# Expert 0's first-64-row path spread over separate PSUM banks for ScalarE and VectorE, from the placement matmuls through the transposes to the two staging copies

A Trainium2 kernel in raw Bass, reviewed for correctness before it was run.

## The reference

~~~python
import math
import jax
import jax.numpy as jnp
from jax import lax
import numpy as np
D_MODEL = 1024
BATCH = 1
SEQ = 128
DEPTH = 1
DEC_BATCH = 1
DEC_SEQ = 256
PAST_LEN = 128
GRID_W = 64
D_SSM = 512
SSM_GROUP = 16
N_SSM_GROUPS = D_SSM // SSM_GROUP
SSM_STATE = 64
N_DIR = 2
D_GMLP = D_MODEL - D_SSM
GMLP_HEADS = 4
GMLP_HEAD_DIM = D_GMLP // GMLP_HEADS
CHUNK = 128
D_MIX = D_SSM + D_GMLP
D_IN = D_SSM + 2 * D_GMLP
N_EXPERTS = 16
N_EXPERT_GROUPS = 4
EXPERTS_PER_GROUP = N_EXPERTS // N_EXPERT_GROUPS
TOP_K = 2
D_EXPERT = 512
N_MOD = 6
EPS = 1e-6
DT_MIN = 1e-3
DT_MAX = 1e-1
kernel_name = "hybrid_s5_gmlp_grouped_moe_diffusion_step"
def _rmsnorm(x, w):
    xf = x.astype(jnp.float32)
    y = xf * lax.rsqrt(jnp.mean(xf * xf, axis=-1, keepdims=True) + EPS)
    return (y * w.astype(jnp.float32)).astype(x.dtype)
def _lin_combine(left, right):
    a_l, b_l = left
    a_r, b_r = right
    return a_r * a_l, a_r * b_l + b_r
def _scan_direction(ug, abar, bbar, cm, s0, reverse):
    L = ug.shape[1]
    bu = jnp.einsum('gnh,blgh->blgn', bbar, ug)
    first = L - 1 if reverse else 0
    last = 0 if reverse else L - 1
    bu = bu.at[:, first].add(abar[None] * s0)
    a = jnp.broadcast_to(abar, bu.shape)
    _, s = lax.associative_scan(_lin_combine, (a, bu), axis=1, reverse=reverse)
    y = jnp.real(jnp.einsum('ghn,blgn->blgh', cm, s))
    return y, s[:, last]
def _ssm_mixer(u, s0, a_re, a_im, log_dt, b_re, b_im, c_re, c_im, d, w_glu):
    bsz, L = u.shape[0], u.shape[1]
    f32 = jnp.float32
    A = lax.complex(a_re.astype(f32), a_im.astype(f32))
    dt = jnp.exp(log_dt.astype(f32))[..., None]
    abar = jnp.exp(A * dt)
    bbar = ((abar - 1.0) / A)[..., None] * lax.complex(b_re.astype(f32), b_im.astype(f32))
    cm = lax.complex(c_re.astype(f32), c_im.astype(f32))
    uf = u.astype(f32)
    ug = uf.reshape(bsz, L, N_SSM_GROUPS, SSM_GROUP).astype(jnp.complex64)
    y_f, s_f = _scan_direction(ug, abar[0], bbar[0], cm[0], s0[:, 0], False)
    y_b, s_b = _scan_direction(ug, abar[1], bbar[1], cm[1], s0[:, 1], True)
    y = (y_f + y_b).reshape(bsz, L, D_SSM) + d.astype(f32) * uf
    y = jax.nn.gelu(y)
    y = y * jax.nn.sigmoid(y @ w_glu.astype(f32))
    st = jnp.stack([s_f, s_b], axis=1)
    return y.astype(u.dtype), jnp.real(st), jnp.imag(st)
def _gmlp_mixer(u, v, ln_w, ln_b, w_s, b_s):
    bsz, L = u.shape[0], u.shape[1]
    vf = v.astype(jnp.float32)
    mu = jnp.mean(vf, axis=-1, keepdims=True)
    var = jnp.mean(jnp.square(vf - mu), axis=-1, keepdims=True)
    vn = ((vf - mu) * lax.rsqrt(var + EPS) * ln_w.astype(jnp.float32) + ln_b.astype(jnp.float32)).astype(u.dtype)
    vc = vn.reshape(bsz, L // CHUNK, CHUNK, GMLP_HEADS, GMLP_HEAD_DIM)
    s = jnp.einsum('hpq,bcqhd->bcphd', w_s, vc) + jnp.transpose(b_s)[None, None, :, :, None]
    return u * s.reshape(bsz, L, D_GMLP)
def _moe(h, router_w, router_b, w_gate, w_up, w_down):
    T = h.shape[0]
    scores = jax.nn.sigmoid((h @ router_w).astype(jnp.float32))
    sel = scores + router_b.astype(jnp.float32)
    grouped = sel.reshape(T, N_EXPERT_GROUPS, EXPERTS_PER_GROUP)
    gscore = lax.top_k(grouped, TOP_K)[0].sum(-1)
    g = jnp.argmax(gscore, axis=-1)
    in_group = jnp.take_along_axis(grouped, g[:, None, None], axis=1)[:, 0]
    _, loc = lax.top_k(in_group, TOP_K)
    expert = g[:, None] * EXPERTS_PER_GROUP + loc
    w = jnp.take_along_axis(scores, expert, axis=1)
    w = w / jnp.sum(w, axis=-1, keepdims=True)
    gates = jnp.sum(jax.nn.one_hot(expert, N_EXPERTS, dtype=jnp.float32) * w[..., None], axis=1)
    hg = jnp.einsum('td,edf->tef', h, w_gate)
    hu = jnp.einsum('td,edf->tef', h, w_up)
    act = jax.nn.silu(hg) * hu * gates[..., None].astype(h.dtype)
    return jnp.einsum('tef,efd->td', act, w_down)
def _layer(x, mod, s0, lp, router_w, router_b):
    shift1, scale1, gate1, shift2, scale2, gate2 = [m[:, None, :] for m in jnp.split(mod, N_MOD, axis=-1)]
    h = _rmsnorm(x, lp['norm1_w']) * (1.0 + scale1) + shift1
    z = h @ lp['w_in']
    u_ssm = z[..., :D_SSM]
    zg = jax.nn.gelu(z[..., D_SSM:])
    u_g, v_g = zg[..., :D_GMLP], zg[..., D_GMLP:]
    y_ssm, st_re, st_im = _ssm_mixer(u_ssm, s0, lp['a_re'], lp['a_im'], lp['log_dt'], lp['b_re'], lp['b_im'],
                                     lp['c_re'], lp['c_im'], lp['d'], lp['w_glu'])
    y_g = _gmlp_mixer(u_g, v_g, lp['ln_w'], lp['ln_b'], lp['w_s'], lp['b_s'])
    x = x + gate1 * (jnp.concatenate([y_ssm, y_g], axis=-1) @ lp['w_out'])
    h2 = _rmsnorm(x, lp['norm2_w']) * (1.0 + scale2) + shift2
    moe_out = _moe(h2.reshape(-1, D_MODEL), router_w, router_b, lp['w_gate'], lp['w_up'], lp['w_down'])
    x = x + gate2 * moe_out.reshape(x.shape)
    return x, st_re, st_im
def setup_inputs(seed: int = 0) -> dict:
    key = jax.random.key(seed)
    ks = jax.random.split(key, 32)
    f32 = jnp.float32
    nrm = lambda k, shape, s: jax.random.normal(k, shape, f32) * s
    n_idx = jnp.arange(SSM_STATE, dtype=f32)
    a_im_base = math.pi * n_idx
    return {
        "x_prompt": nrm(ks[0], (BATCH, SEQ, D_MODEL), 1.0),
        "x_sample": nrm(ks[1], (DEC_BATCH, DEC_SEQ, D_MODEL), 1.0),
        "c": nrm(ks[2], (DEC_BATCH, D_MODEL), 1.0),
        "state_ssm_re": nrm(ks[3], (DEC_BATCH, DEPTH, N_DIR, N_SSM_GROUPS, SSM_STATE), 0.1),
        "state_ssm_im": nrm(ks[4], (DEC_BATCH, DEPTH, N_DIR, N_SSM_GROUPS, SSM_STATE), 0.1),
        "c_ctx": nrm(ks[5], (D_MODEL,), 1.0),
        "norm1_w": 1.0 + nrm(ks[6], (DEPTH, D_MODEL), 0.02),
        "norm2_w": 1.0 + nrm(ks[7], (DEPTH, D_MODEL), 0.02),
        "w_mod": nrm(ks[8], (DEPTH, D_MODEL, N_MOD * D_MODEL), 0.5 * D_MODEL ** -0.5),
        "b_mod": nrm(ks[9], (DEPTH, N_MOD * D_MODEL), 0.02),
        "w_in": nrm(ks[10], (DEPTH, D_MODEL, D_IN), D_MODEL ** -0.5),
        "ssm_a_re": -0.5 + nrm(ks[11], (DEPTH, N_DIR, N_SSM_GROUPS, SSM_STATE), 0.01),
        "ssm_a_im": a_im_base + nrm(ks[12], (DEPTH, N_DIR, N_SSM_GROUPS, SSM_STATE), 0.01),
        "ssm_log_dt": jax.random.uniform(ks[13], (DEPTH, N_DIR, N_SSM_GROUPS), f32, math.log(DT_MIN), math.log(DT_MAX)),
        "ssm_b_re": nrm(ks[14], (DEPTH, N_DIR, N_SSM_GROUPS, SSM_STATE, SSM_GROUP), (0.5 / SSM_GROUP) ** 0.5),
        "ssm_b_im": nrm(ks[15], (DEPTH, N_DIR, N_SSM_GROUPS, SSM_STATE, SSM_GROUP), (0.5 / SSM_GROUP) ** 0.5),
        "ssm_c_re": nrm(ks[16], (DEPTH, N_DIR, N_SSM_GROUPS, SSM_GROUP, SSM_STATE), (0.5 / SSM_STATE) ** 0.5),
        "ssm_c_im": nrm(ks[17], (DEPTH, N_DIR, N_SSM_GROUPS, SSM_GROUP, SSM_STATE), (0.5 / SSM_STATE) ** 0.5),
        "ssm_d": nrm(ks[18], (DEPTH, D_SSM), 1.0),
        "w_glu": nrm(ks[19], (DEPTH, D_SSM, D_SSM), D_SSM ** -0.5),
        "gmlp_ln_w": 1.0 + nrm(ks[20], (DEPTH, D_GMLP), 0.02),
        "gmlp_ln_b": nrm(ks[21], (DEPTH, D_GMLP), 0.02),
        "gmlp_w_s": nrm(ks[22], (DEPTH, GMLP_HEADS, CHUNK, CHUNK), CHUNK ** -0.5),
        "gmlp_b_s": 1.0 + nrm(ks[23], (DEPTH, GMLP_HEADS, CHUNK), 0.02),
        "w_out": nrm(ks[24], (DEPTH, D_MIX, D_MODEL), D_MIX ** -0.5),
        "router_w": nrm(ks[25], (D_MODEL, N_EXPERTS), D_MODEL ** -0.5),
        "router_b": nrm(ks[26], (N_EXPERTS,), 0.01),
        "w_gate": nrm(ks[27], (DEPTH, N_EXPERTS, D_MODEL, D_EXPERT), D_MODEL ** -0.5),
        "w_up": nrm(ks[28], (DEPTH, N_EXPERTS, D_MODEL, D_EXPERT), D_MODEL ** -0.5),
        "w_down": nrm(ks[29], (DEPTH, N_EXPERTS, D_EXPERT, D_MODEL), D_EXPERT ** -0.5),
        "final_norm_w": 1.0 + nrm(ks[30], (D_MODEL,), 0.02),
    }
def reference(x_prompt, x_sample, c, state_ssm_re, state_ssm_im, c_ctx, norm1_w, norm2_w, w_mod, b_mod, w_in,
              ssm_a_re, ssm_a_im, ssm_log_dt, ssm_b_re, ssm_b_im, ssm_c_re, ssm_c_im, ssm_d, w_glu,
              gmlp_ln_w, gmlp_ln_b, gmlp_w_s, gmlp_b_s, w_out, router_w, router_b, w_gate, w_up, w_down,
              final_norm_w):
    f32 = jnp.float32
    bsz_p = x_prompt.shape[0]
    zero_state = lax.complex(jnp.zeros((bsz_p, N_DIR, N_SSM_GROUPS, SSM_STATE), f32),
                             jnp.zeros((bsz_p, N_DIR, N_SSM_GROUPS, SSM_STATE), f32))
    xp = x_prompt
    xs = x_sample
    new_re = []
    new_im = []
    for l in range(DEPTH):
        lp = {
            'norm1_w': norm1_w[l], 'norm2_w': norm2_w[l], 'w_in': w_in[l],
            'a_re': ssm_a_re[l], 'a_im': ssm_a_im[l], 'log_dt': ssm_log_dt[l],
            'b_re': ssm_b_re[l], 'b_im': ssm_b_im[l], 'c_re': ssm_c_re[l], 'c_im': ssm_c_im[l],
            'd': ssm_d[l], 'w_glu': w_glu[l], 'ln_w': gmlp_ln_w[l], 'ln_b': gmlp_ln_b[l],
            'w_s': gmlp_w_s[l], 'b_s': gmlp_b_s[l], 'w_out': w_out[l],
            'w_gate': w_gate[l], 'w_up': w_up[l], 'w_down': w_down[l],
        }
        mod_ctx = jax.nn.silu(c_ctx)[None, :] @ w_mod[l] + b_mod[l]
        xp, st_re, st_im = _layer(xp, mod_ctx, zero_state, lp, router_w, router_b)
        new_re.append(st_re)
        new_im.append(st_im)
        mod_lat = jax.nn.silu(c) @ w_mod[l] + b_mod[l]
        s0 = lax.complex(state_ssm_re[:, l].astype(f32), state_ssm_im[:, l].astype(f32))
        xs, _, _ = _layer(xs, mod_lat, s0, lp, router_w, router_b)
    y_prompt = _rmsnorm(xp, final_norm_w)
    y_sample = _rmsnorm(xs, final_norm_w)
    new_state_ssm_re = jnp.stack(new_re, axis=1)
    new_state_ssm_im = jnp.stack(new_im, axis=1)
    return (y_prompt, y_sample, new_state_ssm_re, new_state_ssm_im)
_drawn_inputs = setup_inputs
def setup_inputs(seed=0):
    import zlib
    import numpy as np
    out = dict(_drawn_inputs(seed))
    spreads = {}
    factors = {'state_ssm_re': 8.0,
     'state_ssm_im': 56.832,
     'norm1_w': 2.888,
     'ssm_a_re': 70.496,
     'ssm_c_re': 3.423,
     'ssm_c_im': 2.979,
     'gmlp_ln_w': 25.217,
     'gmlp_ln_b': 24.249,
     'gmlp_b_s': 21.552,
     'final_norm_w': 7.41,
     'norm2_w': 8.0,
     'router_b': 5.271}
    for name, (base, spread) in spreads.items():
        noise = np.random.default_rng([zlib.crc32(name.encode()), seed]).standard_normal(out[name].shape)
        drawn = base * np.exp(spread * noise) if base else spread * noise
        out[name] = jnp.asarray(drawn.astype(out[name].dtype))
    for name, factor in factors.items():
        out[name] = (out[name] * factor).astype(out[name].dtype)
    return out
~~~

## The kernel before

This version failed with a data race:

~~~text
PsumBankConflict: PSUM bank conflict (core 0): Activation READ(psum) and the earlier DVE READ(psum) both use PSUM bank 2, partitions 0-31, and nothing orders them: the earlier instruction is DVE instruction #425 and engine Activation is only synchronized with DVE instructions through #409. Two engines may not access one 2048-byte PSUM bank within the same 32-partition quadrant at the same time, reads included and whether or not their bytes overlap (here partitions 0-127 on DVE and 0-127 on Activation): the bank is one single-ported RAM per partition and the hardware does not arbitrate. On trn2 the NEFF runs to completion and NRT reports TRAINIUM_NC_ERROR_TYPE_PSUM_COLLISION (NRT_EXEC_COMPLETED_WITH_ERR, code 1004), a colliding read can return corrupted data and a colliding Activation or DVE write is mostly dropped; measured for every pairing of a PE write, an Activation read or write and a DVE read or write in one block, clean across quadrants and across banks. Order the two with a semaphore wait, or put them on different banks. (neuron-cc's scheduler fences such pairs, in a pass concourse does not run; Tile serializes the accesses to each PSUM bank.)
Prior Instruction I-5056 : DVE TensorCopy wait:S[first_ready]>=1 out=[dt.float32@arena_set+49664:[[52992, 128], [1, 256]]] in=[dt.float32@psum_set+1280:[[4096, 128], [1, 256]]]  update:S[first_held]++1
[cut]
~~~

Parts that the change does not touch are left out, as marked.

~~~python
from contextlib import ExitStack
import concourse.bass as bass
from concourse import mybir
F32 = mybir.dt.float32
I32 = mybir.dt.int32
U32 = mybir.dt.uint32
ALU = mybir.AluOpType
ACT = mybir.ActivationFunctionType
AX = mybir.AxisListType
P = 128
D = 1024
KD = D // P
DS = 512
NT = 3
CH = 4
NC = 97
TOK = NC * CH
T0 = [0, 132, 260]
GP = 16
Q = 2 * GP
ROWS = 98
LAT = 33
HEADS = 4
NE = 16
DE = 512
PAIRS = 2 * NT * P
HALF = 64
SORTED = PAIRS + 2 * P
READ = PAIRS + P + HALF
SETS = 3
PASSES = 6
OUT_BANK = (4, 5, 6, 7, 0, 1)
SORT_BANK = ((4, 5), (6, 7), (3, 5), (6, 7), (3, 5), (6, 7))
UNIT = 4096
EPS = 1e-6
PI = 3.141592653589793
BIG = 1.0e30
# ... lines 38 to 46 left out
def build(nc, io):
    ctx = ExitStack()
    with ctx:
        sems = {}
        def S(name):
            if name not in sems:
                sems[name] = ctx.enter_context(nc.semaphore(name))
            return sems[name]
        arena = ctx.enter_context(nc.sbuf_tensor("arena", [P, 9 * UNIT + 16128], F32))
        arena_base = nc.sbuf_base - (9 * UNIT + 16128) * 4
        n_i = ctx.enter_context(nc.sbuf_tensor("n_i", [P, NE], I32))
        off_i = ctx.enter_context(nc.sbuf_tensor("off_i", [P, NE], I32))
        last_i = ctx.enter_context(nc.sbuf_tensor("last_i", [P, NE], I32))
        pos_u = ctx.enter_context(nc.sbuf_tensor("pos_u", [P, 8], U32))
        wts = ctx.enter_context(nc.sbuf_tensor("wts", [P, 8], F32))
        src_u = ctx.enter_context(nc.sbuf_tensor("src_u", [P, 8], U32))
        psum = ctx.enter_context(nc.psum_tensor("psum", [P, 8, 512], F32))
# ... lines 64 to 78 left out
        F = 9 * UNIT
        X = view(F, NT, D)
        h1T = view(F + 3072, KD, TOK)
        yT = h1T
        U = view(F + 6176, GP, NC)
        L = view(F + 7728, GP, P)
# ... lines 85 to 89 left out
        BT = view(slot(7), 2, Q, 16)
# ... lines 91 to 94 left out
        CA = view(slot(3), 2, Q, P)
        BB = [view(slot(5), Q, P), view(slot(2), Q, P)]
        rawB = arena[0:64, slot(6):slot(6) + 2048]
        rawC = arena[0:64, F + 7728:F + 7728 + 2048]
        CT = view(F + 9776, 2, Q, 16)
# ... lines 100 to 103 left out
        V = view(slot(5), 2, 32, ROWS)
# ... lines 105 to 195 left out
        hsd = nc.dram_tensor("sorted_tokens", (SORTED, D), F32, kind="Internal").ap()
        modd = nc.dram_tensor("modulation_rows", (6, 2, D), F32, kind="Internal").ap()
        ysd = nc.dram_tensor("sorted_outputs", (SORTED, D), F32, kind="Internal").ap()
# ... lines 199 to 213 left out
        NPRE = 15
# ... lines 215 to 253 left out
        LAST = NE - 1
# ... lines 255 to 349 left out
        def _(pe):
# ... lines 351 to 354 left out
            pe.wait_ge(S("adt_done"), 1)
            tr(bank[6][:, 128:192], adrow[0:64, :], ident[0:64, 0:64]).then_inc(S("acol_ready"), 1)
            pe.wait_ge(S("cond_in"), 2 * 16)
            tr(bank[7][:, 0:16], vrows[0:16, :], ident[0:16, 0:16]).then_inc(S("cond_ready"), 1)
            pe.wait_ge(S("b_in"), 32)
            for h in range(16):
# ... lines 361 to 403 left out
            tr(bank[5][:, 0:96], vrows[0:96, :], ident[0:96, 0:96])
            tr(bank[5][:, 96:160], srow[0:64, :], ident[0:64, 0:64]).then_inc(S("vec_ready"), 1)
            first_modulation(2)
            first_modulation(3)
# ... lines 408 to 427 left out
            def z_columns(w, c, out):
                for k in range(KD):
                    last = mm(out, w[:, k, c * P:(c + 1) * P], h1T[:, k, :], start=(k == 0), stop=(k == KD - 1))
                return last
            pe.wait_ge(S("put"), 8)
            for n in range(16):
                if n >= 4:
                    pe.wait_ge(S("bt_copied_a") if n % 2 == 0 else S("bt_copied_v"), n // 2 - 1)
                for j in range(4):
                    ri, q = divmod(4 * n + j, Q)
                    last = tr(bank[4 + n % 4][:, j * P:(j + 1) * P], BB[ri][:, q, :], ident[:, :])
                last.then_inc(S("bt_ready"), 1)
            pe.wait_ge(S("u_done_a"), 1)
# ... lines 441 to 443 left out
            for n in range(16):
                if n >= 4:
                    pe.wait_ge(S("v_copied_a") if n % 2 == 0 else S("v_copied_v"), n // 2 - 1)
                for ri in range(2):
                    for j in range(2):
                        q = 2 * n + j
                        c = (2 * ri + j) * NC
                        last = mm(bank[n % 4][:, c:c + NC], Bt[:, ri, q, :], U[:, q % GP, :], start=True, stop=True)
                last.then_inc(S("v_ready"), 1)
            pe.wait_ge(S("put"), 16)
# ... lines 454 to 456 left out
            for s in range(4):
                def kernel_out(g, lo, hi):
                    return bank[6 + s // 2][32 * g:32 * g + 32, (s % 2) * 224 + lo:(s % 2) * 224 + hi]
                for d in range(2):
                    lo, hi, t = ((128, 224, 0), (0, 96, 32))[d]
                    for ri in range(2):
                        for g in range(4):
                            q = d * GP + 4 * s + g
                            mm(kernel_out(g, lo, hi), drive_in(ri, q), CA[:, ri, q, t:t + 96],
                               start=(ri == 0), stop=(ri == 1))
                for d in range(2):
                    for ri in range(2):
                        for g in range(4):
                            q = d * GP + 4 * s + g
                            mm(kernel_out(g, 96, 128), drive_in(ri, q), Cbd[:, ri, q, :],
                               start=(d == 0 and ri == 0), stop=False)
                for g in range(4):
                    last = mm(kernel_out(g, 96, 128), ident[0:32, 0:32], diagD[0:32, 4 * s + g, :],
                              start=False, stop=True)
            last.then_inc(S("lk_ready"), 1)
# ... lines 477 to 492 left out
            for t in range(NT):
# ... lines 494 to 496 left out
                for k in range(KD):
                    last = mm(bank[b][:, :], h1T[:, k, T0[t]:T0[t] + P], w[:, k, :],
                              start=(k == 0), stop=(k == KD - 1))
                last.then_inc(S("zv_ready") if t < 2 else S("unit_used"), 1)
# ... lines 501 to 503 left out
            for h in range(HEADS):
                last = tr(bank[4][:, h * P:(h + 1) * P], wsraw[:, h, :], ident[:, :])
            last.then_inc(S("ws_ready"), 1)
            pe.wait_ge(S("mrow_done"), 6)
            pe.wait_ge(S("lat_states"), 1)
            pe.wait_ge(S("ctx_states"), 1)
            for b in range(4):
                for c in range(4):
                    gp = 4 * c + b
                    out = bank[b][:, c * NC:(c + 1) * NC]
                    mm(out, L[:, gp, :], U[:, gp, :], start=True, stop=False)
                    for d in range(2):
                        for ri in range(2):
                            last = mm(out, CA[:, ri, d * GP + gp, :],
                                      V[:, d, ri * GP + gp, d:d + NC],
                                      start=False, stop=(d == 1 and ri == 1))
                last.then_inc(S("y_ready"), 1)
            pe.wait_ge(S("ws_copied"), 1)
            for t in range(NT):
                pe.wait_ge(S("vn_done"), t + 1)
                b = (7, 5, 6)[t]
                for h in range(HEADS):
                    last = mm(bank[b][:, h * P:(h + 1) * P], vn[:, t, h * P:(h + 1) * P], wsT[:, h, :],
                              start=True, stop=True)
                last.then_inc(S("spatial_ready"), 1)
            pe.wait_ge(S("fin_done"), 1)
            tr(bank[4][0:64, 0:P], fin.rearrange("p a b -> p (a b)"), ident[:, :]).then_inc(S("states_ready"), 1)
            pe.wait_ge(S("wglu_in"), 16)
            pe.wait_ge(S("g_done"), 16)
            for c in range(4):
                for k in range(4):
                    last = mm(bank[c][:, 0:TOK], wglu[:, k, c * P:(c + 1) * P], gT[:, k, :],
                              start=(k == 0), stop=(k == 3))
                last.then_inc(S("glu_ready"), 1)
            def out_part(t, h, k0):
                for k in range(k0, k0 + 4):
                    last = mm(bank[OUT_BANK[2 * t + h]][:, :], yT[:, k, T0[t]:T0[t] + P], wout[h][:, k, :],
                              start=(k == 4), stop=(k == 3))
                return last
# ... lines 543 to 551 left out
            def h2_columns(t, b):
                pe.wait_ge(S("h2_done"), t + 1)
                for h in range(2):
                    for k in range(4 * h, 4 * h + 4):
                        last = tr(bank[b + h][:, (k % 4) * P:(k % 4) * P + P], h2[:, t, k * P:(k + 1) * P], ident[:, :])
                    last.then_inc(S("h2t_ready"), 1)
            def route(t):
                pe.wait_ge(S("h2t_copied"), 2 * t + 2)
                for k in range(KD):
                    last = mm(bank[7][:, t * NE:(t + 1) * NE], h2T[:, k, t * P:(t + 1) * P], router_w[:, k, :],
                              start=(k == 0), stop=(k == KD - 1))
                return last
# ... lines 564 to 579 left out
            pe.wait_ge(S("tri_done"), 1)
            mm(bank[3][:, 0:NT * NE + NE + 1], tri[:, :], chosen_row, start=True, stop=False)
            pe.wait_ge(S("before_done"), 1)
            mm(bank[3][:, NE:NT * NE + NE + 1], ones[:, :], before, start=False, stop=True).then_inc(S("ranks_ready"), 1)
            def sorted_columns(t):
                pe.wait_ge(S(f"hs_in{t}"), 16)
                for h in range(2):
                    if t >= 2:
                        pe.wait_ge(S("hs_copied_a") if h == 0 else S("hs_copied_v"), t - 1)
                    for kk in range(4):
                        k = 4 * h + kk
                        last = tr(bank[SORT_BANK[t][h]][:, kk * P:(kk + 1) * P],
                                  hsr[:, t, :].rearrange("p (q k) -> p k q", k=KD)[:, k, :], ident[:, :])
                    last.then_inc(S("hs_ready"), 1)
            pe.wait_ge(S("exp_done"), 1)
            pe.wait_ge(S("mrow_done"), 8)
            def gate_up(j, at, fresh, side=0):
                gu = expert_weights(j)[0]
                pe.wait_ge(S("x_staged"), at + 1)
                if fresh is not None:
                    pe.wait_ge(S(f"gu_in{j}"), fresh * 32)
                for k in range(KD):
                    for t in range(2):
                        last = mm(bank[0][HALF * t:HALF * t + HALF, :], xs[:, side, k, :],
                                  gu[:, :, k, t * 256:t * 256 + 256], start=(k == 0), stop=(k == KD - 1))
                last.then_inc(S("gated"), 1)
            def down(j, fresh, turned, evacuated):
# ... lines 607 to 610 left out
                for s in range(2):
                    for t in range(2):
                        for h in range(2):
                            last = mm(bank[4][HALF * h:HALF * h + HALF, :],
                                      hiddenT[:, s * P + t * HALF:s * P + t * HALF + HALF],
                                      dn[:, 2 * t + s, h * 512:h * 512 + 512],
                                      start=(s == 0 and t == 0), stop=(s == 1 and t == 1))
                last.then_inc(S("downed"), 1)
            def transposes(at):
                pe.wait_ge(S("multiplied"), at + 1)
                for s in range(2):
                    last = tr(bank[2][:, s * P:s * P + P], hidden[:, s * P:s * P + P], ident[:, :])
                last.then_inc(S("crossed"), 1)
            def skipped(e, done):
                pe.wait_ge(S("gated"), turn(done, e))
                pe.wait_ge(S("crossed"), turn(done, e))
                pe.wait_ge(S("downed"), turn(done, e))
                pe.sem_inc(S("gated"), PASSES - done)
                pe.sem_inc(S("crossed"), PASSES - done)
                pe.sem_inc(S("downed"), PASSES - done)
            def other_sorted_columns():
                pe.wait_ge(S("late_copied"), 2)
                for t in range(1, 6):
                    sorted_columns(t)
                pe.wait_ge(S("hs_copied_a"), 6)
                pe.wait_ge(S("hs_copied_v"), 6)
            def expert_rest(j, e, use, is_first=False):
                n = pe.value_load(n_i[0:1, bass.ds(e, 1)], min_val=0, max_val=NT * P)
                with pe.If(n > HALF):
                    gate_up(j, turn(1, e), None, 1)
                    down(j, use + 1, turn(1, e), turn(0, e))
                    transposes(turn(1, e))
                    if is_first:
                        other_sorted_columns()
                    with pe.If(n > P):
                        gate_up(j, turn(2, e), None)
                        down(j, use + 1, turn(2, e), turn(1, e))
                        transposes(turn(2, e))
                        with pe.If(n > P + HALF):
                            with pe.Fori(3, PASSES) as q:
                                gate_up(j, q + turn(0, e), None)
                                down(j, use + 1, q + turn(0, e), q + turn(0, e) + -1)
                                transposes(q + turn(0, e))
                        with pe.Else():
                            skipped(e, 3)
                    with pe.Else():
                        skipped(e, 2)
                with pe.Else():
                    if is_first:
                        other_sorted_columns()
                    skipped(e, 1)
            pe.sem_inc(S("downed"), 1)
            pe.wait_ge(S("placed"), 1)
            for t in range(NT):
                for h in range(2):
                    last = mm(bank[2][HALF * h:HALF * h + HALF, :], places[:, t, :],
                              h2[:, t, :].rearrange("p (q k) -> p k q", k=KD)[:, 4 * h:4 * h + 4, :],
                              start=(t == 0), stop=(t == NT - 1))
            last.then_inc(S("first_ready"), 1)
            pe.wait_ge(S("first_held"), 2)
            for kk in range(4):
                last = tr(bank[1][:, kk * P:kk * P + P], first_rows[:, kk * P:kk * P + P], ident[:, :])
            last.then_inc(S("first_sorted"), 1)
            pe.wait_ge(S("first_staged"), 1)
            gate_up(0, 0, 1)
            sorted_columns(0)
            pe.wait_ge(S("onehots_done"), 1)
            for i in range(2 * NT):
                last = tr(bank[1 + 2 * (i // 4)][:, (i % 4) * P:(i % 4) * P + P], onehots[:, i // NT, i % NT, :],
                          ident[:, :])
            last.then_inc(S("late_ready"), 1)
            transposes(0)
            pe.wait_ge(S("int_done"), 1)
            def three_experts(i):
                for j in range(SETS):
                    e = i * SETS + j
                    expert_rest(j, e, i, is_first=(isinstance(e, int) and e == 0))
                    if j == 2:
                        down(j, i + 1, turn(PASSES, e), turn(PASSES - 1, e))
                    gate_up((j + 1) % SETS, turn(0, e + 1), i + (j + 1) // SETS + 1)
                    if j < 2:
                        down(j, i + 1, turn(PASSES, e), turn(PASSES - 1, e))
                    transposes(turn(0, e + 1))
            three_experts(0)
            with pe.Fori(1, 5) as i:
                three_experts(i)
            expert_rest(0, LAST, 5)
            down(0, 6, turn(PASSES, LAST), turn(PASSES - 1, LAST))
            pe.wait_ge(S("late_copied"), 2)
            for t in range(NT):
                for part, ready in ((0, "held_scaled"), (1, "last_scaled")):
                    pe.wait_ge(S(ready), min(t, 1) + 1)
                    for h in range(2):
                        half = slice(HALF * h, HALF * h + HALF)
                        last = mm(late_bank(t)[:, h, :], late_T[half, part, t, :],
                                  late_y[half, part, min(t, 1), :], start=(part == 0), stop=(part == 1))
                last.then_inc(S("late_added"), 1)
        @block.scalar
        def _(act):
            A = nc.scalar.activation
            a = Steps(act, S("act_own"))
            for i, name in enumerate(("ssm_a_re", "ssm_a_im")):
                act.dma_start(arow[32 * i:32 * i + 32, :],
                              io[name][0].rearrange("d (g t) n -> (d g) (t n)", t=2)).then_inc(S("a_in"), 16)
# ... lines 715 to 738 left out
            for t in range(NT):
                A(xn[:, t, :], X[:, t, :], ACT.Copy, scale=st[:, 6 + t:7 + t]).then_inc(S("xn_done"), 1)
            def put(i):
                if i == 0:
# ... lines 743 to 750 left out
                for g in range(2):
                    c = 2 * sign + g
                    last = A(out[:, :, 16 * g:16 * g + 16], made[i % 4], ACT.Copy, scale=side[:, c:c + 1])
                last.then_inc(S("put"), 1)
            for i in range(4):
                put(i)
            act.wait_ge(S("unit_used"), 4)
            for t in range(2):
                last = A(mrow1[:, t * D:t * D + 512], bank[4][32 * t:32 * t + 2, :], ACT.Copy)
            last.then_inc(S("mod_a_rows"), 1)
            act.wait_ge(S("aff1_done"), 1)
# ... lines 762 to 772 left out
            for n in range(0, 16, 2):
                b, t = divmod(n // 2, CH)
                last = A(chunk_dst(t, b), chunk_src(t, b), ACT.Copy)
                if n == 14:
                    last.then_inc(S("u_done_a"), 1)
                act.wait_ge(S("bt_ready"), n + 1)
                ri, q = divmod(4 * n, Q)
                A(Bt[:, ri, q:q + 4, :], bank[4 + n % 4][:, :].rearrange("p (a b) -> p a b", a=4),
                  ACT.Copy).then_inc(S("bt_copied_a"), 1)
            for n in range(0, 16, 2):
                act.wait_ge(S("v_ready"), n + 1)
# ... lines 784 to 786 left out
                for ri in range(2):
                    last = A(V[:, dr, ri * GP + g0:ri * GP + g0 + 2, 1 - dr:1 - dr + NC],
                             bank[n % 4][:, 2 * ri * NC:2 * ri * NC + 2 * NC].rearrange("p (g j) -> p g j", g=2),
                             ACT.Copy)
                last.then_inc(S("v_copied_a"), 1)
            def kernel_row(ti):
                for g in range(4):
                    last = A(L.rearrange("p (b h x) c -> p b h x c", b=2, h=2)[32 * ti:32 * ti + 32, :, :, g, :],
                             psum[32 * g:32 * g + 32, 6:8, 0:448].rearrange("p b (h c) -> p b h c", h=2)[
                                 :, :, :, 96 - 32 * ti:224 - 32 * ti], ACT.Copy)
                return last
            act.wait_ge(S("lk_ready"), 1)
# ... lines 799 to 806 left out
            def row_half(i):
# ... lines 808 to 813 left out
                for t in range(4):
                    last = A(mrow[:, c + t * P:c + t * P + P], bank[b][32 * t:32 * t + 2, 0:P], ACT.Copy)
                last.then_inc(S("mrow_done"), 1)
                if i % 2 == 1:
# ... lines 818 to 829 left out
            act.wait_ge(S("ws_ready"), 1)
            A(wsT.rearrange("p a b -> p (a b)"), bank[4][:, :], ACT.Copy).then_inc(S("ws_copied"), 1)
            ln_root()
            for m in (2, 4, 3):
# ... lines 834 to 842 left out
                          modd[2].rearrange("s d -> (s d)").partition_broadcast(P)).then_inc(S("g1_in"), 16)
            for c in range(4):
                act.wait_ge(S("glu_ready"), c + 1)
                A(sgm[:, c, :], bank[c][:, 0:TOK], ACT.Sigmoid).then_inc(S("sgm_done"), 1)
            act.wait_ge(S("yt_done"), 4)
            for i, m in enumerate((4, 3)):
                act.wait_ge(S(f"modd_in{m}"), 16)
                act.dma_start(abrows[:, i].rearrange("p a b -> p (a b)"),
                              modd[m].rearrange("s d -> (s d)").partition_broadcast(P)).then_inc(S("ab_in"), 16)
                if i == 0:
                    act.dma_start(n2rows, io["norm2_w"][0].partition_broadcast(P)).then_inc(S("ab_in"), 16)
            A(warm[:, 1:2], epsc[:, :], ACT.Sqrt)
            def square(t):
                act.wait_ge(S("x1_done"), 2 * t + 2)
                a(A(h2[:, t, :], X[:, t, :], ACT.Square, accum_out=st[:, t:t + 1]))
                a.settle()
                A(st[:, 3 + t:4 + t], st[:, t:t + 1], ACT.Sqrt, bias=epsc[:, 0:1],
                  scale=1.0 / D).then_inc(S("root2_done"), 1)
            def h2_copy(n):
                act.wait_ge(S("h2t_ready"), n + 1)
                if n == 0:
                    act.wait_ge(S("wo_ready"), 6)
                t, h = divmod(n, 2)
                A(h2T[:, 4 * h:4 * h + 4, t * P:(t + 1) * P],
                  bank[(2, 4, 2)[t] + h][:, :].rearrange("p (a b) -> p a b", a=4),
                  ACT.Copy).then_inc(S("h2t_copied"), 1)
            square(0)
            square(1)
            h2_copy(0)
            h2_copy(1)
            square(2)
            h2_copy(2)
            h2_copy(3)
            row_half(6)
            h2_copy(4)
            act.wait_ge(S("logits_ready"), 1)
            A(r1.rearrange("p a b -> p (a b)"), bank[7][:, 0:NT * NE], ACT.Exp, scale=-1.0).then_inc(S("exp_done"), 1)
            row_half(7)
            A(warm[:, 0:1], epsc[:, :], ACT.Silu)
            act.wait_ge(S("first_ready"), 1)
            A(first_rows[:, 0:256], bank[2][:, 0:256], ACT.Copy).then_inc(S("first_held"), 1)
            act.wait_ge(S("first_sorted"), 1)
            A(xs[:, 0, 0:4, :], bank[1][:, :].rearrange("p (k h j) -> p h k j", k=4, h=2)[:, 0],
              ACT.Copy).then_inc(S("first_staged"), 1)
            def gate(at):
                act.wait_ge(S("gated"), at + 1)
                A(sg[:, :], bank[0][:, 0:256], ACT.Silu).then_inc(S("silued"), 1)
            def sorted_copy(t):
                act.wait_ge(S("hs_ready"), 2 * t + 1)
                A(hTs[:, 0:4, t * P:(t + 1) * P], bank[SORT_BANK[t][0]][:, :].rearrange("p (a b) -> p a b", a=4),
                  ACT.Copy).then_inc(S("hs_copied_a"), 1)
            gate(0)
            sorted_copy(0)
            act.wait_ge(S("late_ready"), 1)
            for i in range(2):
                n = 4 - 2 * i
                A(late_T.rearrange("p a t c -> p (a t c)")[:, 512 * i:512 * i + n * P], bank[1 + 2 * i][:, 0:n * P],
                  ACT.Copy).then_inc(S("late_copied"), 1)
            act.wait_ge(S("int_done"), 1)
            act.sem_inc(S("evacuated"), 1)
            act.sem_inc(S("written"), 32)
            act.wait_ge(S("pad_sent"), 48)
            def evacuate(y, downed, before, row):
                act.wait_ge(S("downed"), downed + 1)
                A(ystage[:, y, :], bank[4][:, :], ACT.Copy).then_inc(S("evacuated"), 1)
                act.wait_ge(S("evacuated"), before + 2)
                act.wait_ge(S("written"), before * 32 + 32)
                for h in range(2):
                    act.dma_start(ysd[bass.ds(row, HALF), h * 512:h * 512 + 512],
                                  ystage[HALF * h:HALF * h + HALF, y, :]).then_inc(S("written"), 16)
            def skipped(e, done):
                act.wait_ge(S("silued"), turn(done, e))
                act.wait_ge(S("evacuated"), turn(done, e))
                act.sem_inc(S("silued"), PASSES - done)
                act.sem_inc(S("evacuated"), PASSES - done)
                act.sem_inc(S("written"), 32 * (PASSES - done))
            def expert_rest(e, y, is_first=False):
                n = act.value_load(n_i[0:1, bass.ds(e, 1)], min_val=0, max_val=NT * P)
                A(warm[:, 0:1], epsc[:, :], ACT.Silu)
                with act.If(n > HALF):
                    start = act.value_load(off_i[0:1, bass.ds(e, 1)], min_val=0, max_val=PAIRS - HALF)
                    gate(turn(1, e))
                    evacuate(2, turn(1, e), turn(0, e), start)
                    if is_first:
                        for t in range(1, 6):
                            sorted_copy(t)
# ... lines 929 to 962 left out
            def weigh(t, k):
                act.wait_ge(S(f"picked_in{t}"), 32)
                A(picked[:, t, k, :], picked[:, t, k, :], ACT.Copy,
                  scale=wts[:, 3 * k + t:3 * k + t + 1]).then_inc(S("weighed"), 1)
            def hold(q):
# ... lines 968 to 970 left out
                else:
                    act.wait_ge(S("late_written"), 32 * q)
                A(ystage[:, 0, :], bank[4][:, :], ACT.Copy).then_inc(S("evacuated"), 1)
            def send(q, row):
                act.wait_ge(S("evacuated"), turn(q, LAST) + 2)
# ... lines 976 to 1033 left out
        def _(dve):
            V_ = nc.vector
# ... lines 1036 to 1246 left out
            def second_norm(t):
                dve.wait_ge(S("root2_done"), t + 1)
                v(V_.reciprocal(st[:, 6 + t:7 + t], st[:, 3 + t:4 + t]))
                if t == 0:
                    dve.wait_ge(S("ab_in"), 48)
                    dve.wait_ge(S("a2_done"), 1)
                v(stt(h2[:, t, :], X[:, t, :], st[:, 6 + t:7 + t], abrows[:, 0, min(t, 1), :], ALU.mult, ALU.mult))
                tt(h2[:, t, :], h2[:, t, :], abrows[:, 1, min(t, 1), :], ALU.add).then_inc(S("h2_done"), 1)
            for n in range(3):
                add_out(n)
# ... lines 1257 to 1312 left out
            for t in range(NT):
                d(ts(places[:, t, :], count_row, spot[:, t:t + 1], None, ALU.is_equal))
            d.settle()
            for t in range(NT):
                last = stt(places[:, t, :], count_row, spot[:, 3 + t:4 + t], places[:, t, :], ALU.is_equal, ALU.add)
            last.then_inc(S("placed"), 1)
            d(cp(n_i[:, :], cnt))
# ... lines 1320 to 1339 left out
            def stage_x(row, side=0):
                cp(xs[:, side], hTs[:, :, bass.ds(row, HALF)]).then_inc(S("x_staged"), 1)
            def multiply(at):
                dve.wait_ge(S("silued"), at + 1)
# ... lines 1344 to 1346 left out
                cp(hiddenT[:, :], bank[2][:, 0:256]).then_inc(S("turned"), 1)
            def skipped(e, done):
                dve.wait_ge(S("x_staged"), turn(max(done, 2), e))
                dve.wait_ge(S("multiplied"), turn(done, e))
                dve.wait_ge(S("turned"), turn(done, e))
                dve.sem_inc(S("x_staged"), PASSES - max(done, 2))
                dve.sem_inc(S("multiplied"), PASSES - done)
                dve.sem_inc(S("turned"), PASSES - done)
            def other_sorted_copies():
                for t in range(1, 6):
                    sorted_copy(t)
                dve.wait_ge(S("hs_copied_a"), 6)
                dve.wait_ge(S("hs_copied_v"), 6)
                dve.wait_ge(S("pad_done"), 1)
            def expert_rest(e, is_first=False):
                n = dve.value_load(n_i[0:1, bass.ds(e, 1)], min_val=0, max_val=NT * P)
                with dve.If(n > HALF):
                    turn_over(turn(1, e))
                    multiply(turn(1, e))
                    if is_first:
                        other_sorted_copies()
                    with dve.If(n > P):
                        s1 = dve.value_load(off_i[0:1, bass.ds(e, 1)], min_val=0, max_val=PAIRS - P)
                        stage_x(s1 + P)
                        turn_over(turn(2, e))
                        multiply(turn(2, e))
                        with dve.If(n > P + HALF):
                            s2 = dve.value_load(off_i[0:1, bass.ds(e, 1)], min_val=0, max_val=PAIRS - P - HALF)
                            for q in range(3, PASSES):
                                stage_x(s2 + q * HALF)
                                turn_over(turn(q, e))
                                multiply(turn(q, e))
                        with dve.Else():
                            skipped(e, 3)
                    with dve.Else():
                        skipped(e, 2)
                with dve.Else():
                    if is_first:
                        other_sorted_copies()
                    skipped(e, 1)
            dve.sem_inc(S("turned"), 1)
            dve.wait_ge(S("first_ready"), 1)
            cp(first_rows[:, 256:512], bank[2][:, 256:512]).then_inc(S("first_held"), 1)
            dve.wait_ge(S("first_sorted"), 1)
            cp(xs[:, 0, 4:8, :], bank[1][:, :].rearrange("p (k h j) -> p h k j", k=4, h=2)[:, 1]
               ).then_inc(S("x_staged"), 1)
            pos, start, from_held = g1.rearrange(flat)[:, 0:6], r2[:, 1, LAST:LAST + 1], r2[:, 0, 0:1]
            held_w, last_w, held_at = (g.rearrange(flat)[:, 0:6] for g in (g2, g3, g4))
            last_at = sel[:, 2, 0:6]
            v(stt(from_held, start, -float(HALF), off[:, LAST:LAST + 1], ALU.add, ALU.max))
            d(ts(held_at, pos, from_held, None, ALU.subtract))
            v(ts(held_w, pos, from_held, None, ALU.is_ge))
            d(ts(last_w, pos, start, None, ALU.is_ge))
            v(stt(mk[:, 0, 0:6], held_w, float(PAIRS), pos, ALU.mult, ALU.max))
            d(cp(src_u[:, 0:6], mk[:, 0, 0:6]))
            d(tt(held_w, held_w, wts[:, 0:6], ALU.mult))
            v(tt(last_w, last_w, wts[:, 0:6], ALU.mult))
            d(ts(last_at, pos, start, None, ALU.subtract))
            d(tt(wts[:, 0:6], wts[:, 0:6], held_w, ALU.subtract))
            v(tt(held_w, held_w, last_w, ALU.subtract))
            dve.wait_ge(S("tri_done"), 3)
            counts = count_row.unsqueeze(1).broadcast_to([P, 2, HALF])
            for part, at, weight in ((0, held_at, held_w), (1, last_at, last_w)):
                for t in range(NT):
                    o = onehots[:, part, t, :].rearrange("p (h j) -> p h j", h=2)
                    second = tri[:, :].rearrange("p (h j) -> p h j", h=2)
                    d(ts(o, counts, at[:, t:t + 1], weight[:, t:t + 1], ALU.is_equal, ALU.mult))
                    v(ts(second, counts, at[:, 3 + t:4 + t], weight[:, 3 + t:4 + t], ALU.is_equal, ALU.mult))
                    v(tt(o, o, second, ALU.add))
            dve.sem_inc(S("onehots_done"), 1)
            multiply(0)
            sorted_copy(0)
            dve.wait_ge(S("hs_copied_a"), 1)
            dve.wait_ge(S("hs_copied_v"), 1)
            stage_x(HALF, 1)
            def to_next(e):
                nxt = dve.value_load(off_i[0:1, bass.ds(e + 1, 1)], min_val=0, max_val=PAIRS)
                stage_x(nxt)
                turn_over(turn(PASSES, e))
                stage_x(nxt + HALF, 1)
                multiply(turn(0, e + 1))
            expert_rest(0, is_first=True)
            to_next(0)
            with dve.Fori(1, NE - 1) as e:
                expert_rest(e)
                to_next(e)
            def join(t):
                n = 3 * t
# ... lines 1435 to 1441 left out
            def skip_last(done):
                dve.wait_ge(S("x_staged"), turn(max(done, 2), LAST))
                dve.wait_ge(S("multiplied"), turn(done, LAST))
                dve.wait_ge(S("turned"), turn(done, LAST))
                dve.sem_inc(S("x_staged"), PASSES - max(done, 2))
                dve.sem_inc(S("multiplied"), PASSES - done)
                dve.sem_inc(S("turned"), PASSES - done)
# ... lines 1449 to 1504 left out
        def _(pool):
            G = nc.gpsimd
            p = Steps(pool, S("pool_own"))
            def w(ins):
                p(ins)
                p.settle()
            w(G.memset(ident[:, :], 0.0))
            G.affine_select(out=ident[:, :], in_=ident[:, :], compare_op=ALU.not_equal, fill=1.0, base=0,
                            pattern=[[-1, P]], channel_multiplier=1).then_inc(S("ident_ready"), 1)
            for i, name in enumerate(("state_ssm_re", "state_ssm_im")):
# ... lines 1515 to 1529 left out
            p(G.tensor_copy(Bbd[:, GP:Q, :], BB[0][:, GP:Q, 0:32]))
            p(G.tensor_tensor(diagD[0:32], ident[0:32, 0:32].unsqueeze(1).broadcast_to([32, GP, 32]),
                            vecT[0:32, 80:96].unsqueeze(2).broadcast_to([32, GP, 32]), ALU.mult))
            pool.wait_ge(S("raw_copied"), 4)
# ... lines 1534 to 1572 left out
            for i in range(3):
                pool.dma_start(ysd[PAIRS + (i - 1) * P:PAIRS + i * P, :], h2[:, 0, :]).then_inc(S("pad_sent"), 16)
            pool.wait_ge(S("routed"), 1)
            for k in range(2):
                for t in range(NT):
                    pool.indirect_dma_start(
                        out=hsd, out_offset=bass.IndirectOffsetOnAxis(ap=pos_u[:, 3 * k + t:3 * k + t + 1], axis=0),
                        in_=h2[:, t, :], in_offset=None).then_inc(S("tok_sent"), 16)
            G.memset(hTs[:, :, PAIRS:READ], 0.0).then_inc(S("pad_done"), 1)
            pool.wait_ge(S("written"), 32 * (turn(0, LAST) + 1))
# ... lines 1583 to 1594 left out
IN_NAMES = ["x_prompt", "x_sample", "c", "state_ssm_re", "state_ssm_im", "c_ctx", "norm1_w", "norm2_w", "w_mod",
# ... lines 1596 to 1598 left out
OUTS = [("out_p", (1, 128, 1024)), ("out_s", (1, 256, 1024)), ("out_re", (1, 1, 2, 32, 64)),
        ("out_im", (1, 1, 2, 32, 64))]
def kernel(**inputs):
# ... lines 1602 to 1606 left out
    for name in IN_NAMES:
        a = np.ascontiguousarray(inputs[name])
        arrays[f"in_{name}"] = a
        io[name] = nc.dram_tensor(f"in_{name}", a.shape, mybir.dt.from_np(a.dtype), kind="ExternalInput").ap()
    for name, shape in OUTS:
        io[name] = nc.dram_tensor(name, shape, F32, kind="ExternalOutput").ap()
# ... lines 1613 to 1616 left out
~~~

## The change

The first 64 sorted rows are built on chip by one-hot matmuls and transposed straight into `xs`, so expert 0 need not wait for the DRAM round trip. ScalarE and VectorE each evacuate half of the result, and previously both halves lay in one bank. Now each engine gets its own bank: 2 and 3 for the placed rows, 1 and 0 for their transposes. The order of the columns in `first_rows` and `xs` is meant to stay the same.

~~~diff
--- before.py
+++ after.py
@@ -661,16 +661,18 @@
                     skipped(e, 1)
             pe.sem_inc(S("downed"), 1)
             pe.wait_ge(S("placed"), 1)
             for t in range(NT):
-                for h in range(2):
-                    last = mm(bank[2][HALF * h:HALF * h + HALF, :], places[:, t, :],
-                              h2[:, t, :].rearrange("p (q k) -> p k q", k=KD)[:, 4 * h:4 * h + 4, :],
-                              start=(t == 0), stop=(t == NT - 1))
+                for b in range(2):
+                    for h in range(2):
+                        k = 4 * h + 2 * b
+                        last = mm(bank[2 + b][HALF * h:HALF * h + HALF, 0:256], places[:, t, :],
+                                  h2[:, t, :].rearrange("p (q k) -> p k q", k=KD)[:, k:k + 2, :],
+                                  start=(t == 0), stop=(t == NT - 1))
             last.then_inc(S("first_ready"), 1)
             pe.wait_ge(S("first_held"), 2)
             for kk in range(4):
-                last = tr(bank[1][:, kk * P:kk * P + P], first_rows[:, kk * P:kk * P + P], ident[:, :])
+                last = tr(bank[1 - kk // 2][:, kk % 2 * P:kk % 2 * P + P], first_rows[:, kk * P:kk * P + P], ident[:, :])
             last.then_inc(S("first_sorted"), 1)
             pe.wait_ge(S("first_staged"), 1)
             gate_up(0, 0, 1)
             sorted_columns(0)
@@ -881,10 +883,10 @@
             A(warm[:, 0:1], epsc[:, :], ACT.Silu)
             act.wait_ge(S("first_ready"), 1)
             A(first_rows[:, 0:256], bank[2][:, 0:256], ACT.Copy).then_inc(S("first_held"), 1)
             act.wait_ge(S("first_sorted"), 1)
-            A(xs[:, 0, 0:4, :], bank[1][:, :].rearrange("p (k h j) -> p h k j", k=4, h=2)[:, 0],
-              ACT.Copy).then_inc(S("first_staged"), 1)
+            A(xs[:, 0].rearrange("p (h k) j -> p h k j", h=2)[:, :, 0:2, :],
+              bank[1][:, 0:256].rearrange("p (k h j) -> p h k j", k=2, h=2), ACT.Copy).then_inc(S("first_staged"), 1)
             def gate(at):
                 act.wait_ge(S("gated"), at + 1)
                 A(sg[:, :], bank[0][:, 0:256], ACT.Silu).then_inc(S("silued"), 1)
             def sorted_copy(t):
@@ -1385,12 +1387,12 @@
                         other_sorted_copies()
                     skipped(e, 1)
             dve.sem_inc(S("turned"), 1)
             dve.wait_ge(S("first_ready"), 1)
-            cp(first_rows[:, 256:512], bank[2][:, 256:512]).then_inc(S("first_held"), 1)
+            cp(first_rows[:, 256:512], bank[3][:, 0:256]).then_inc(S("first_held"), 1)
             dve.wait_ge(S("first_sorted"), 1)
-            cp(xs[:, 0, 4:8, :], bank[1][:, :].rearrange("p (k h j) -> p h k j", k=4, h=2)[:, 1]
-               ).then_inc(S("x_staged"), 1)
+            cp(xs[:, 0].rearrange("p (h k) j -> p h k j", h=2)[:, :, 2:4, :],
+               bank[0][:, 0:256].rearrange("p (k h j) -> p h k j", k=2, h=2)).then_inc(S("x_staged"), 1)
             pos, start, from_held = g1.rearrange(flat)[:, 0:6], r2[:, 1, LAST:LAST + 1], r2[:, 0, 0:1]
             held_w, last_w, held_at = (g.rearrange(flat)[:, 0:6] for g in (g2, g3, g4))
             last_at = sel[:, 2, 0:6]
             v(stt(from_held, start, -float(HALF), off[:, LAST:LAST + 1], ALU.add, ALU.max))
~~~

## The check

The check is the build for the chip, then a run in the instruction-level simulator with its race detector on. The run must end, and the outputs must be finite and agree with the reference within bounds. The ways it can end:

A. it passes
B. a data race: two accesses to the same memory (SBUF, PSUM or DRAM) that nothing orders, a PSUM bank conflict among them
C. a semaphore race: a wait that different increments can meet, or an increment or clear that is not ordered with a wait and can change what the wait sees
D. deadlock or hang: instructions wait on each other for ever, whether the build finds the cycle, the simulator stops, or the run times out
E. NaN or inf turns up in an output or on the way
F. wrong values: finite, but they differ from the reference by more than the check allows
G. a read of memory that was never written or still holds another tile's data, or an access out of bounds
H. the build refuses the kernel: no space, an operand or instruction that the hardware rules do not allow, or a check of the builder such as low-precision accumulation
I. the chip stops the program with an error

## The review, before the run

**Layout of the placed rows.** The matmul puts `k = 4 * h + 2 * b` and the next `k` into `bank[2 + b]`, partitions 64h to 64h+63, columns 0:256. With kk = 2b + j, `first_rows` column kk·128 + q at row 64h + r still holds feature chunk 4h + kk. This is the old layout.

**Layout of the transposes.** `bank[1 - kk // 2]` with `kk % 2 * P` puts kk 0,1 in bank 1 and kk 2,3 in bank 0. Both copies view 256 columns as (k=2, h=2, j=64). They write `xs` chunks 4h+0..1 (ScalarE) and 4h+2..3 (VectorE). All eight chunks are covered once, and every column read has been written. The patterns have three free dimensions, as `kernel_row` already uses on ScalarE.

**Accumulation.** Each bank and half has one group over t, with `start=(t == 0)`. The two h halves lie in different quadrants and the two b groups in different banks, so no start clears another group's bits. Safe.

**ScalarE against VectorE.** The reported pair is gone: ScalarE reads bank 2 and VectorE reads bank 3. The second pair, which shared bank 1, is gone too: ScalarE reads bank 1 and VectorE reads bank 0.

**Bank 0 reuse.** `gate_up(0, 0, 1)` overwrites bank 0. It waits for `x_staged` >= 1, which VectorE's bank 0 copy raises. Earlier readers are covered by `mrow_done` >= 8, and by `placed` for the `add_out` reads.

**Banks 1, 2 and 3 afterwards.** The late transposes write banks 1 and 3 after `first_staged`, `first_held` >= 2 and `onehots_done`. `transposes(0)` writes bank 2 after `first_held`. Safe.

**Counts.** `first_held` gets one increment from each engine against a wait for 2. `first_ready`, `first_sorted`, `first_staged` and `x_staged` keep their old counts. No new wait cycle appears.

**Bank 3 before the new write: least trusted.** Bank 3 holds the routing result, `bank[3][:, 0:NT * NE + NE + 1]`: 48 rank columns plus 17 more that look like the expert totals. The new placement matmuls write columns 0:256 of that bank on all 128 partitions. The only order against VectorE is `pe.wait_ge(S("placed"), 1)`.

VectorE raises `placed` on the last `places` operation, and the next line is `d(cp(n_i[:, :], cnt))`. The earlier error report supports this gap. ScalarE, after `first_ready`, was synchronized with VectorE only through #409, while the `first_rows` copy was #425. The integer copies therefore fall in the unordered stretch.

If `cnt` (or `off`) is a view of bank 3, the PE write and that VectorE read are unordered on one bank and quadrant, and the counts may be overwritten. The Trainium skill page on PSUM says such accesses must be guarded by bank and quadrant, whatever the addresses.

Before the change the next bank 3 write came after `onehots_done`, which follows every late read, so the old code would have hidden this. The definition of `cnt` is not shown. Producing NE + 1 columns by matmul suggests a scan that reads PSUM directly, with a leading zero column. A small SBUF copy would make the change clean.

**Numerics.** One-hot matmuls over `h2` do the same arithmetic as before; only the output bank differs.

If `cnt` is in SBUF, the remaining risk is code further on that the earlier stop kept from being reached.

Chances: A 38%, B 49%, C 2%, D 3%, E 1%, F 4%, G 1%, H 2%, I 0%.

Forecast: B.

## The result

The version failed with a data race.

~~~text
PsumBankConflict: PSUM bank conflict (core 0): PE WRITE(psum) and the earlier DVE READ(psum) both use PSUM bank 3, partitions 0-31, and nothing orders them: the earlier instruction is DVE instruction #414 and engine PE is only synchronized with DVE instructions through #409. Two engines may not access one 2048-byte PSUM bank within the same 32-partition quadrant at the same time, reads included and whether or not their bytes overlap (here partitions 0-127 on DVE and 0-63 on PE): the bank is one single-ported RAM per partition and the hardware does not arbitrate. On trn2 the NEFF runs to completion and NRT reports TRAINIUM_NC_ERROR_TYPE_PSUM_COLLISION (NRT_EXEC_COMPLETED_WITH_ERR, code 1004), a colliding read can return corrupted data and a colliding Activation or DVE write is mostly dropped; measured for every pairing of a PE write, an Activation read or write and a DVE read or write in one block, clean across quadrants and across banks. Order the two with a semaphore wait, or put them on different banks. (neuron-cc's scheduler fences such pairs, in a pass concourse does not run; Tile serializes the accesses to each PSUM bank.)
Prior Instruction I-5038 : DVE TensorScalarPtr out=[dt.float32@arena_set+28096:[[52992, 128], [1, 16]]] in=[dt.float32@psum_set+1585:[[4096, 128], [1, 16]], 192, 3] op0=AluOpType.is_gt reverse0=False op1=AluOpType.mult reverse1=False apply_transpose=False is_tensor_scalar_addr=False is_scalar_tensor_tensor=False is_tensor_tensor_scan=False negate_second_output=False  update:S[dve_own]++1
Current Instruction I-1303 :  PE Matmult out=[dt.float32@psum_set+1536:[[4096, 64], [1, 256]]] in=[dt.float32@arena_set+24578:[[52992, 128], [1, 2], [8, 128]], dt.float32@arena_set+49152:[[52992, 128], [1, 64]]] start_tensor_calc=True stop_tensor_calc=False tile_size=(128, 64) tile_position=(0, 0) 
~~~

## The repair

A later version passed the same check. Against the failing version:

~~~diff
--- before.py
+++ after.py
@@ -659,19 +659,19 @@
                     if is_first:
                         other_sorted_columns()
                     skipped(e, 1)
             pe.sem_inc(S("downed"), 1)
             pe.wait_ge(S("placed"), 1)
             for t in range(NT):
                 for b in range(2):
                     for h in range(2):
                         k = 4 * h + 2 * b
-                        last = mm(bank[2 + b][HALF * h:HALF * h + HALF, 0:256], places[:, t, :],
+                        last = mm(bank[2 + 3 * b][HALF * h:HALF * h + HALF, 0:256], places[:, t, :],
                                   h2[:, t, :].rearrange("p (q k) -> p k q", k=KD)[:, k:k + 2, :],
                                   start=(t == 0), stop=(t == NT - 1))
             last.then_inc(S("first_ready"), 1)
             pe.wait_ge(S("first_held"), 2)
             for kk in range(4):
                 last = tr(bank[1 - kk // 2][:, kk % 2 * P:kk % 2 * P + P], first_rows[:, kk * P:kk * P + P], ident[:, :])
             last.then_inc(S("first_sorted"), 1)
             pe.wait_ge(S("first_staged"), 1)
             gate_up(0, 0, 1)
@@ -1382,19 +1382,19 @@
                             skipped(e, 3)
                     with dve.Else():
                         skipped(e, 2)
                 with dve.Else():
                     if is_first:
                         other_sorted_copies()
                     skipped(e, 1)
             dve.sem_inc(S("turned"), 1)
             dve.wait_ge(S("first_ready"), 1)
-            cp(first_rows[:, 256:512], bank[3][:, 0:256]).then_inc(S("first_held"), 1)
+            cp(first_rows[:, 256:512], bank[5][:, 0:256]).then_inc(S("first_held"), 1)
             dve.wait_ge(S("first_sorted"), 1)
             cp(xs[:, 0].rearrange("p (h k) j -> p h k j", h=2)[:, :, 2:4, :],
                bank[0][:, 0:256].rearrange("p (k h j) -> p h k j", k=2, h=2)).then_inc(S("x_staged"), 1)
             pos, start, from_held = g1.rearrange(flat)[:, 0:6], r2[:, 1, LAST:LAST + 1], r2[:, 0, 0:1]
             held_w, last_w, held_at = (g.rearrange(flat)[:, 0:6] for g in (g2, g3, g4))
             last_at = sel[:, 2, 0:6]
             v(stt(from_held, start, -float(HALF), off[:, LAST:LAST + 1], ALU.add, ALU.max))
             d(ts(held_at, pos, from_held, None, ALU.subtract))
             v(ts(held_w, pos, from_held, None, ALU.is_ge))
~~~

## Which parts matter

Each of these was run through the same check:

- only the part of the repair at lines 668 to 668 (from `last = mm(bank[2 + b][HALF * h:HALF * h + HALF, 0:256], places[:, t, :`) of the failing version: gave wrong values ("output 0 (1, 128, 1024): relative error 3.427e-01 (under 2e-2 is asked for); farthest at (0, 73, 801): -26.568452835083008 for 23.0264892578125 / output 1 (1, 256, 1024): relative error 4.635e-01 (under 2e-2 is asked for); farthest at (0, 8, 146): 52.13877868652344 for -11.333572387695312 / output 2 (1, 1, 2, 32, 64): relative error 5.988e-06 (under 2e-2 is asked for); farthest at (0, 0, 0, 19, 57): 0.02261912077665329 for 0.02262081205844879")
- only the part of the repair at lines 1391 to 1391 (from `cp(first_rows[:, 256:512], bank[3][:, 0:256]).then_inc(S("first_held")`) of the failing version: failed with a data race, as before

## Why

**The fault.** The change moved half of the placed rows into bank 3 while VectorE still had a read of that bank ahead of it. The line is `last = mm(bank[2 + b][HALF * h:HALF * h + HALF, 0:256], places[:, t, :],`, which for b = 1 writes columns 0:256 of bank 3.

Bank 3 already held the routing result. PE writes it with `mm(bank[3][:, 0:NT * NE + NE + 1], tri[:, :], chosen_row, start=True, stop=False)` and the `ones` matmul after it. That is 3·16 + 16 + 1 = 65 columns.

**Reading the message.** A bank is 512 fp32 columns, so bank 3 starts at 3·512 = 1536. The VectorE operand `psum_set+1585` is therefore column 49 of bank 3, and `[1, 16]` makes it columns 49 to 64: the last 16 of the 65. The instruction compares them with 192 and multiplies by 3. Its source line is among those left out.

The PE instruction writes `psum_set+1536`, 64 partitions and 256 columns, with `start_tensor_calc=True`. Bank 3 means b = 1, partitions 0-63 mean h = 0, and the start flag means t = 0. So it is the first bank 3 matmul of the loop, the trip with k = 2.

**Why nothing orders them.** PE's gate is `pe.wait_ge(S("placed"), 1)`. VectorE raises `placed` on the last `places` operation, and the report puts PE's knowledge of VectorE at #409. The read is #414, so it lies past that gate. PE may write bank 3 before, during or after the read. The output columns 0:256 also cover columns 49 to 64, so this is an overwrite of live data as well as a shared bank.

The placement matmuls of the version before wrote only bank 2. Its next visible write to bank 3 was in the `late_ready` transposes, behind `onehots_done`, which VectorE raises after this read.

**The repair.** `bank[2 + 3 * b]` gives banks 2 and 5, and VectorE copies from `bank[5][:, 0:256]`. PE then leaves bank 3 alone until the late transposes. This is a cure: the unordered write is gone and the routing columns survive for their reader.

As far as the lines shown go, bank 5 is free at that point. ScalarE's `h2_copy(3)` reads it, and `route(1)`, whose call is left out, makes PE wait for `h2t_copied` >= 4. Its next writer, `sorted_columns(0)` through `SORT_BANK`, comes after PE has waited for `first_held` >= 2.

**The parts decide that both lines are needed.** With only the matmul line changed, VectorE still copied columns 0:256 of bank 3, which no longer held placed rows. Outputs 0 and 1 had relative errors 3.427e-01 and 4.635e-01, while output 2 had 5.988e-06. With only the copy line changed, PE still wrote bank 3 and the data race remained.

The split of the transposes over banks 1 and 0, and the rearranged `xs` views, stay unchanged in the passing version and have no part in the fault.

**Not settled.** The definition of `cnt` is left out. The 16 columns match the NE expert totals, so `cnt` is probably that view and `d(cp(n_i[:, :], cnt))` another exposed read, but the message names only #414. That #409 is the instruction that raises `placed` fits the code and is not printed. Keeping bank 3, raising a semaphore on the completion of VectorE's last read of it and making PE wait for that before the placement matmuls would also order the pair; not run.

## On a chip

Yes: the Trainium skill's page on PSUM reports that a matmul racing a VectorE read on one bank and quadrant raises `PSUM_COLLISION` (status 1004) and that colliding reads mostly return wrong data. By the code, a matmul that lands before the read would also replace columns 49 to 64 with placed rows, so VectorE would compute from wrong numbers even without a collision in time. Whether the timing on a chip brings the two together was not run.

## The review in hindsight

The forecast was right, and so was the place. The deciding step was to ask what bank 3 held before the new write: the review counted 48 rank columns plus 17 more in `bank[3][:, 0:NT * NE + NE + 1]`, and set them against the single gate `pe.wait_ge(S("placed"), 1)`.

It then used the earlier report, #409 against #425, to show that VectorE had unordered work after `placed`. The new message repeats the #409 and puts the read at #414, inside that stretch. The guess of a leading column before the expert totals also fits: the read starts at column 49, not 48.

The review expected the integer copies of `cnt` to be the reader. The tool named a compare-and-multiply from left-out lines on 16 of the 17 columns, so the mechanism is the same. With the definition of `cnt` left out, the 38% kept for a pass was reasonable. Apart from bank 5 in place of bank 3, the layout, accumulation and semaphore counts it called safe are unchanged in the version that passed.

## What to carry to other kernels

When a change moves a result to another PSUM bank to separate two engines, list everything that bank still holds and find the last access to it on each engine. Then check that the new write waits for a semaphore raised on the completion of that access or of a later instruction ordered after it; a semaphore raised on an earlier instruction of that engine covers nothing that follows it. Change the producer's bank and the consumer's bank together: here one without the other gave wrong values or left the race.
